# A change to a kernel

A Trainium2 kernel in Tile. Each change is traced through the code before it is run; then its result is given, and at the end why.

## The inputs

From the reference program:

~~~python
D_MODEL = 2048
BATCH = 1
SEQ = 512
DEPTH = 2
EPS = 1e-6
GLA_HEADS = 4
GLA_DK = D_MODEL // 16
GLA_DV = D_MODEL // 8
GLA_LOWRANK = 16
GLA_TAU = 16.0
GLA_CHUNK = 64
FOX_HEADS = 8
FOX_DH = D_MODEL // 16
FOX_W = FOX_HEADS * FOX_DH
FOX_BLOCK = 128
S5_WIDTH = D_MODEL
S5_GROUP_CH = 16
S5_GROUPS = S5_WIDTH // S5_GROUP_CH
S5_STATE = 64
N_EVEN = (DEPTH + 1) // 2
N_ODD = DEPTH // 2
AB_SIZES = (GLA_HEADS * GLA_DK, GLA_HEADS * GLA_DK, GLA_HEADS * GLA_DV, GLA_LOWRANK, GLA_HEADS * GLA_DV,
            FOX_W, FOX_W, FOX_W, FOX_HEADS, FOX_W)
AB_IN = sum(AB_SIZES)
MIX_W = GLA_HEADS * GLA_DV + FOX_W
NORM_EPS = 1e-6
BLOCK = 128
LRU_WIDTH = 1024
LRU_BLOCKS = 8
LRU_BLOCK_DIM = LRU_WIDTH // LRU_BLOCKS
CONV_WIDTH = 4
LRU_C = 8.0
SWA_Q_HEADS = 16
SWA_KV_HEADS = 2
SWA_HEAD_DIM = 64
SWA_GROUP = SWA_Q_HEADS // SWA_KV_HEADS
SWA_WIDTH = SWA_Q_HEADS * SWA_HEAD_DIM
SWA_KV_WIDTH = SWA_KV_HEADS * SWA_HEAD_DIM
WINDOW = 128
EVEN_IN = sum(EVEN_SPLITS)
MLA_V = 128
def setup_inputs(seed=0):
    out = dict(first_inputs(seed))
    for name, value in second_inputs(seed + 1).items():
        if name != "x":
            out[name + "_2"] = value
    return out
def setup_inputs(seed=0):
    import zlib
    import numpy as np
    out = dict(_drawn_inputs(seed))
    spreads = {}
    factors = {'ab_norm_g': 5.398,
     'gla_alpha_b': 8.0,
     'gla_head_g': 8.0,
     'fox_f_b': 4.986,
     'c_norm_g': 8.0,
     's5_lambda_re': 64.0,
     's5_lambda_im': 35.216,
     's5_log_step': 36.8,
     's5_b_re': 49.52,
     's5_b_im': 49.832,
     's5_c_re': 49.848,
     's5_c_im': 49.424,
     'glu_b': 8.0,
     'final_norm_g': 4.814,
     'l0_gate_x_b_2': 24.819,
     'l0_gate_a_b_2': 38.659,
     'l0_sinks_2': 8.0,
     'l1_q_norm_2': 8.0,
     'l1_kv_norm_2': 8.0,
     'l1_lambda_q1_2': 8.0,
     'l1_lambda_q2_2': 3.821,
     'l1_subln_2': 29.61}
    for name, (base, spread) in spreads.items():
        noise = np.random.default_rng([zlib.crc32(name.encode()), seed]).standard_normal(out[name].shape)
        drawn = base * np.exp(spread * noise) if base else spread * noise
        out[name] = __import__('jax').numpy.asarray(drawn.astype(out[name].dtype))
    for name, factor in factors.items():
        out[name] = (out[name] * factor).astype(out[name].dtype)
    return out
~~~

## The kernel

This version passes the check below. Parts that the changes do not touch are left out, as marked.

~~~python
import math
from contextlib import ExitStack, contextmanager
import numpy as np
import concourse.bacc as bacc
import concourse.bass as bass
import concourse.tile as tile
from concourse import mybir
from concourse.bass_utils import run_bass_kernel_spmd
F32 = mybir.dt.float32
F32R = mybir.dt.float32r
BF16 = mybir.dt.bfloat16
I32 = mybir.dt.int32
U8 = mybir.dt.uint8
AF = mybir.ActivationFunctionType
ALU = mybir.AluOpType
AX = mybir.AxisListType
PSUM = bass.MemoryType.PSUM
DRAM = bass.MemoryType.DRAM
P = 128
S = 512
D = 2048
KT = D // P
EPS = 1e-6
NEG = -1e30
LEVELS = (1, 2, 4, 8, 16, 32, 64)
LAMBDA_INIT = 0.8 - 0.6 * math.exp(-0.3)
def shape_constants():
# ... lines 28 to 30 left out
    prev = np.where(i[None, :] <= i[:, None], np.float32(NEG), np.float32(0)).astype(np.float32)
    half = 32
    freq = np.power(np.float32(10000.0), -np.arange(half, dtype=np.float32) / np.float32(half)).astype(np.float32)
    ang = (np.arange(S, dtype=np.float32)[None, :] * freq[:, None]).astype(np.float32)
    cos, sin = np.cos(ang).astype(np.float32), np.sin(ang).astype(np.float32)
# ... lines 36 to 39 left out
    for s in LEVELS:
        q = np.arange(64)
        blk, off = q // s, q % s
        kb, ko = i // (2 * s), i % (2 * s)
        masks.append((kb[:, None] == blk[None, :]) & (ko[:, None] < s))
    lm = np.concatenate(masks + [np.eye(P, dtype=bool)], 1).astype(np.float32)
    return {
# ... lines 47 to 50 left out
COLS = (("ab_g", "ab_norm_g"), ("head_g", "gla_head_g"), ("alpha_b", "gla_alpha_b"), ("c_g", "c_norm_g"),
# ... lines 52 to 54 left out
def layout(inputs):
# ... lines 56 to 58 left out
    for name, key in COLS:
        if key in a:
            v = a.pop(key).reshape(-1, P)
            cols.append(v)
            where[name] = (n, len(v))
            n += len(v)
# ... lines 65 to 72 left out
        bc = np.zeros((16, 2, 64, 896), b.dtype)
# ... lines 74 to 84 left out
class Net:
    def __init__(self, nc, tc, ctx, I, col):
# ... lines 87 to 89 left out
        self.cp = en(tc.tile_pool(name="cp", bufs=1))
        self.sp = en(tc.tile_pool(name="sp", bufs=1))
        self.pp = en(tc.tile_pool(name="pp", bufs=1, space=PSUM))
        self.dp = en(tc.tile_pool(name="dp", bufs=1, space=DRAM))
        self.BUFS = dict(wraw=3, whl=4, ha=8, hb=3, hc=4, vs=4, wk=4, wt=2, ge=2, pt=2, bc=2, tk=4, sm=8, smb=2,
                         rawa=8, rawb=8, hl=16)
        self.PSB = dict(pj=4, sc=2, tr=1, po=1)
        self.dma = nc.sync
        self.setup()
    def name(self, tag):
        self.n += 1
        return f"{tag}{self.n}"
    def t(self, tag, shape, dtype=F32):
        return self.sp.tile(shape, dtype, name=self.name(tag), tag=tag, bufs=self.BUFS.get(tag, 1))
    def wk(self, tag="wk"):
        return self.t(tag, [P, S])
    def ps(self, tag):
        return self.pp.tile([P, S], F32, name=self.name(tag), tag=tag, bufs=self.PSB[tag])
    def hd(self, tag, dtype=F32):
        return self.t(tag, [P, S], dtype)
    def raw(self, kt):
        return self.hd("rawa" if kt < 8 else "rawb")
    def act(self, out, in_, func=AF.Copy, **kw):
        return self.nc.scalar.activation(out, in_, func, **kw)
    def tt(self, out, a, b, op, eng=None):
        return (eng or self.nc.vector).tensor_tensor(out, a, b, op=op)
    def stt(self, out, a, s, b, op0, op1, **kw):
        return self.nc.vector.scalar_tensor_tensor(out, a, s, b, op0=op0, op1=op1, **kw)
    def ts(self, out, a, s1, s2=None, op0=ALU.mult, op1=None, eng=None):
        e = eng or self.nc.vector
        if op1 is None:
            return e.tensor_scalar(out, a, s1, None, op0=op0)
        return e.tensor_scalar(out, a, s1, s2, op0=op0, op1=op1)
    def mm(self, out, l, r, start=True, stop=True):
        return self.nc.tensor.matmul(out, l, r, start=start, stop=stop)
    def tr(self, out, in_):
        k = in_.shape[0]
        return self.nc.tensor.transpose(out, in_, self.ident[:k, :k])
    @contextmanager
    def after(self, instructions):
        with ExitStack() as st:
            for i in instructions:
                st.enter_context(self.tc.issue_after(i.ins))
            yield
    def setup(self):
        nc, I, cp = self.nc, self.I, self.cp
        self.ident = cp.tile([P, P], F32, name="ident")
        self.dma.dma_start(self.ident, I["cf"][:, 0:128])
        stage = self.t("wk", [P, S])
        self.dma.dma_start(stage[:, 0:384], I["cf"][:, 128:512])
        self.identb = cp.tile([P, P], BF16, name="identb")
        nc.vector.tensor_copy(self.identb, self.ident)
        self.maskb = cp.tile([P, 3, P], BF16, name="maskb")
        nc.vector.tensor_copy(self.maskb.rearrange("p a b -> p (a b)"), stage[:, 0:384])
        self.ones = cp.tile([P, 1], F32, name="ones")
        nc.vector.memset(self.ones, 1.0)
        self.onesr = cp.tile([P, P], F32R, name="onesr")
        self.act(self.onesr, self.ones.to_broadcast([P, P]))
        self.mhalf = cp.tile([P, 4], F32, name="mhalf")
        nc.gpsimd.memset(self.mhalf, -0.5)
        n = I["cols"].shape[1]
        self.cols = cp.tile([P, n], F32, name="cols")
        with self.tc.high_priority(offset=2000):
            nc.scalar.dma_start(self.cols, I["cols"])
    def c(self, name, i=0):
        o = self.col[name][0] + i
        return self.cols[:, o:o + 1]
    def cs(self, name):
        o, n = self.col[name]
        return self.cols[:, o:o + n]
    def split(self, dst_hi, dst_lo, src, g=None):
        if g is None:
            self.act(dst_hi, src)
            self.tt(dst_lo, src, dst_hi.bitcast(F32), ALU.subtract)
        else:
            self.act(dst_hi, src, scale=g)
            self.stt(dst_lo, src, g, dst_hi.bitcast(F32), ALU.mult, ALU.subtract)
    def split_all(self, raws, gname=None, perm=False):
        out = []
        for kt, src in enumerate(raws):
            h = self.t("hl", [P, 2, S], F32R)
            hi, lo = h[:, 0], h[:, 1]
            if perm:
                src = src.rearrange("p (n t) -> p t n", t=4)
                hi = hi.rearrange("p (t n) -> p t n", t=4)
                lo = lo.rearrange("p (t n) -> p t n", t=4)
            self.split(hi, lo, src, gname and gname(kt))
            out.append(h)
        return lambda kt, part: out[kt][:, part]
    CW = 256
    def wpiece(self, src, k0, n, ncol):
        shape = [2, self.CW] if ncol <= self.CW else [1, ncol]
        with self.tc.high_priority(offset=600):
            raw = self.t("wraw", [P] + shape)
            src(k0, n, raw)
            whl = self.t("whl", [P, 2] + shape, F32R)
            self.split(whl[:, 0, 0:n, 0:ncol], whl[:, 1, 0:n, 0:ncol], raw[:, 0:n, 0:ncol])
        return whl
    def wcols(self, w, *segs):
        def src(k0, n, dst):
            o = 0
            for c0, wd in segs:
                self.dma.dma_start(dst[:, 0:n, o:o + wd],
                                   w[k0 * P:(k0 + n) * P, c0:c0 + wd].rearrange("(k p) f -> p k f", p=P))
                o += wd
        return src
    PARTS = ((0, 0), (0, 1), (1, 0))
    def chunkF(self, h, nk, src, ncol, evac):
        nf = ncol // P
        pts = [self.ps("pj") for _ in range(nf)]
        for k0 in range(0, nk, 2):
            n = min(2, nk - k0)
            whl = self.wpiece(src, k0, n, ncol)
            for f in range(nf):
                fs = slice(f * P, (f + 1) * P)
                for j in range(n):
                    kt = k0 + j
                    for m, (a, b) in enumerate(self.PARTS):
                        self.mm(pts[f], whl[:, a, j, fs], h(kt, b),
                                start=(kt == 0 and m == 0), stop=(kt == nk - 1 and m == 2))
                if k0 + n == nk:
                    evac(f, pts[f])
    def chunkT(self, h, nk, src, ncol, evac):
        pts = [self.ps("pj") for t in range(4)]
        step = 2 if ncol <= self.CW else 1
        for k0 in range(0, nk, step):
            n = min(step, nk - k0)
            whl = self.wpiece(src, k0, n, ncol)
            for t in range(4):
                tsl = slice(t * P, (t + 1) * P)
                for j in range(n):
                    kt = k0 + j
                    for m, (a, b) in enumerate(self.PARTS):
                        self.mm(pts[t][:, 0:ncol], h(kt, a)[:, tsl], whl[:, b, j, 0:ncol],
                                start=(kt == 0 and m == 0), stop=(kt == nk - 1 and m == 2))
                if k0 + n == nk:
                    evac(t, pts[t][:, 0:ncol])
    def projF(self, h, nk, w, c0, ncol, evac):
        for o in range(0, ncol, self.CW):
            self.chunkF(h, nk, self.wcols(w, (c0 + o, min(self.CW, ncol - o))), min(self.CW, ncol - o),
                        lambda f, ps, o=o: evac(o // P + f, ps))
    def bcast(self, tok, bc=None, tag="tr"):
        parts = self.t("tk", [P, 2, 4], F32R)
        self.split(parts[:, 0], parts[:, 1], tok)
        pb = self.ps(tag)
        for i in range(2):
            dg = self.hd("wt", F32R)
            self.tt(dg.rearrange("p (t m) -> p t m", t=4),
                    self.ident.unsqueeze(1).to_broadcast([P, 4, P]),
                    parts[:, i].bitcast(F32).unsqueeze(2).to_broadcast([P, 4, P]), ALU.mult)
            self.mm(pb, self.onesr, dg, start=(i == 0), stop=(i == 1))
        if bc is None:
            bc = self.t("bc", [P, S])
        self.act(bc, pb)
        return bc
    def colsum(self, accs, perm=False, tag="tr"):
        accs = accs if isinstance(accs, list) else [accs]
        pt = self.ps(tag)
        for t in range(4):
            for i, acc in enumerate(accs):
                av = acc.rearrange("p (n t) -> p t n", t=4) if perm else acc.rearrange("p (t n) -> p t n", t=4)
                self.mm(pt[:, t:t + 1], av[:, t], self.ones, start=(i == 0), stop=(i == len(accs) - 1))
        return pt[:, 0:4]
    def rsqrt(self, ss, dim, mul=None):
        m = self.t("tk", [P, 4])
        if mul is None:
            self.ts(m, ss, 1.0 / dim, EPS, ALU.mult, ALU.add)
        else:
            self.stt(m, ss, 1.0 / dim, mul, ALU.mult, ALU.mult)
            self.ts(m, m, EPS, None, ALU.add)
        r = self.t("tk", [P, 4])
        self.nc.gpsimd.tensor_tensor(r, m, self.mhalf, op=ALU.pow)
        return r
    def sumsq(self, raws):
        acc = self.t("acc", [P, S])
        for kt, r in enumerate(raws):
            self.square_into(acc, r, kt == 0)
        return acc
    def square_into(self, acc, x, first):
        if first:
            self.act(acc, x, AF.Square)
        else:
            q = self.wk("wt")
            self.act(q, x, AF.Square)
            self.tt(acc, acc, q, ALU.add, eng=self.nc.gpsimd)
    def silu2(self, ps, bc, out=None):
        g = self.wk("ge")
        self.tt(g, ps, bc, ALU.mult)
        th = self.wk("ge")
        self.act(th, g, AF.Tanh, scale=0.5)
        out = th if out is None else out
        self.stt(out, th, 1.0, g, ALU.add, ALU.mult)
        return out
    def new_mix(self):
        self.mix, self.first = [None] * KT, {}
    def mixt(self, kt):
        if self.mix[kt] is None:
            self.mix[kt] = self.raw(kt)
        return self.mix[kt]
    def gate(self, kt0, bc):
        def evac(f, ps):
            m = self.mixt(kt0 + f)
            if kt0 + f in self.first:
                s2 = self.silu2(ps, bc)
                self.stt(m, s2, 0.5, m, ALU.mult, ALU.mult)
            else:
                self.first[kt0 + f] = True
                self.silu2(ps, bc, m)
        return evac
    def put(self, kt, o, col=None, row=None):
        m = self.mixt(kt)
        gated = kt in self.first
        self.first[kt] = True
        if col is not None:
            dst = self.wk() if gated else m
            self.stt(dst, o, col, row, ALU.mult, ALU.mult)
            o = dst
        elif not gated:
            self.act(m, o)
        if gated:
            self.stt(m, o, 0.5, m, ALU.mult, ALU.mult)
    def load_x(self, x):
        raws, self.xd = [], []
        for kt in range(KT):
            self.xd.append(x[kt * P:(kt + 1) * P])
            r = self.raw(kt)
            with self.tc.high_priority(offset=540 - 8 * kt):
                self.dma.dma_start(r, self.xd[kt])
            raws.append(r)
        return raws
    def store_x(self, kt, r):
        d = self.dp.tile([P, S], F32, name=self.name("xd"), tag=f"xd{kt}", bufs=2)
        self.dma.dma_start(d, r)
        self.xd[kt] = d
    def w_out(self, h, w, perm=False, fac=None, fold=None, store=True, beside=None):
        raws = []
        accs = [self.t("acc", [P, S])]
        acc2 = self.t("acc2", [P, S]) if fold else None
# ... lines 328 to 355 left out
        return raws, accs, acc2
    def norm(self, acc, perm=False):
        tok = self.rsqrt(self.colsum(acc, perm, "sc"), D)
        return tok, self.bcast(tok, tag="sc")
    def final_out(self, raws, acc, gname, out):
        bc = self.norm(acc)[1]
        for kt, r in enumerate(raws):
            o = self.hd(("ha", "hc")[kt % 2])
            if kt % 3 == 1:
                self.act(r, r, scale=self.c(gname, kt))
                self.tt(o, r, bc, ALU.mult, eng=self.nc.gpsimd)
            else:
                self.stt(o, r, self.c(gname, kt), bc, ALU.mult, ALU.mult)
            (self.nc.sync if kt % 2 else self.nc.scalar).dma_start(out[kt * P:(kt + 1) * P], o)
    def transpose_into(self, pt, t, probs, n, eng):
        pb = self.ps("tr")
        for a in range(n):
            self.tr(pb[:, a * P:(a + 1) * P], probs[:, a * P:(a + 1) * P])
        o = t * (t + 1) // 2 * P
        if eng:
            self.act(pt[:, o:o + n * P], pb[:, 0:n * P])
        else:
            self.nc.vector.tensor_copy(pt[:, o:o + n * P], pb[:, 0:n * P])
    def softmax_tile(self, n, scores, scale, bias=None, rowmul=None):
        w = n * P
        pb = self.ps("sc")
        scores(pb[:, 0:w])
        st = self.t("sm", [P, 4])
        mx, nm, sums, r = [st[:, i:i + 1] for i in range(4)]
        pr = self.wk()
        if bias is None:
            self.nc.vector.tensor_reduce(mx, pb[:, 0:w], axis=AX.X, op=ALU.max)
            self.ts(nm, mx, -scale)
            self.act(pr[:, 0:w], pb[:, 0:w], AF.Exp, scale=scale, bias=nm, accum_out=sums)
        else:
            self.nc.vector.tensor_tensor_reduce(
                out=pr[:, 0:w], in0=pb[:, 0:w], in1=bias[:, 0:w], scale=scale, scalar=-3e38,
                op0=ALU.add, op1=ALU.max, accum_out=mx)
            self.ts(nm, mx, -1.0)
            self.act(pr[:, 0:w], pr[:, 0:w], AF.Exp, bias=nm, accum_out=sums)
        self.nc.vector.reciprocal(r, sums)
        return pr, r
    def causal_scores(self, t, pairs):
        def scores(pb):
            w = pb.shape[1]
            for i, (q, k) in enumerate(pairs):
                self.mm(pb, q[:, t * P:(t + 1) * P], k[:, 0:w], start=(i == 0), stop=False)
            self.mm(pb[:, w - P:w], self.identb, self.maskb[:, 1], start=False, stop=True)
        return scores
    def pv(self, pt, v):
        po = self.ps("po")
        for t in range(4):
            o = t * (t + 1) // 2 * P
            for kt in range(t + 1):
                self.mm(po[:, t * P:(t + 1) * P], v(kt), pt[:, o + kt * P:o + (kt + 1) * P],
                        start=(kt == 0), stop=(kt == t))
        return po
    def layer_ab(self, raws, beside=None):
# ... lines 414 to 416 left out
        tok, bc = self.norm(self.sumsq(raws))
# ... lines 418 to 423 left out
        def ev_q(f, ps):
            gq[f] = self.hd("ha")
            self.stt(gq[f], ps, dh ** -0.5, bc, ALU.mult, ALU.mult)
        def ev_k(f, ps):
            gk[f] = self.hd("ha")
            self.tt(gk[f], ps, bc, ALU.mult)
# ... lines 430 to 437 left out
        fb = self.cp.tile([40, 1], F32, name="fb")
# ... lines 439 to 441 left out
        def ev_v(slab):
            def e(t, ps):
                self.act(slab[:, t], ps[:, 0:256], scale=tok[:, t:t + 1])
            return e
        def gla_v(hh):
            gv[hh] = self.t("vs", [P, 4, 256])
            self.chunkT(h, KT, self.wcols(w, (ov + 256 * hh, 256)), 256, ev_v(gv[hh]))
# ... lines 449 to 452 left out
        def ev_n(t, ps):
            for a, b, n in ((0, 256, 16), (32, 272, 8)):
                self.ts(sn[:, t, a:a + n], ps[:, b:b + n], tok[:, t:t + 1])
            self.tr(pn[0:40, t * P:(t + 1) * P], sn[:, t])
            ev_v(gv[0])(t, ps)
# ... lines 458 to 463 left out
        for hh in range(4):
# ... lines 465 to 476 left out
        order.append(self.act(zf[zr], zf[zr], AF.Exp, scale=-1.0))
# ... lines 478 to 480 left out
        for hh in range(4):
# ... lines 482 to 486 left out
        cd = self.dp.tile([8, S], F32, name="cdecay")
        self.dma.dma_start(cd, zf[zr])
        B = lmt[:, 144:176].rearrange("p (h c) -> p h c", h=4)
        for hh in range(4):
            nc.vector.tensor_copy(B[:, hh], gb[hh][:, 63::64])
        OF = lmt[:, 176:272].rearrange("p (l h c) -> p l h c", l=3, h=4)
# ... lines 493 to 506 left out
        def gla_scores(hh):
            q, k, b = gq[hh], gk[hh], gb[hh]
            at = self.t("pt", [P, 1280])
            AD = at[:, 0:512]
# ... lines 511 to 572 left out
            ats[hh] = at
        def gla_out(hh):
            at = ats[hh]
            AD, A1, A2 = at[:, 0:512], at[:, 512:768], at[:, 768:1280]
# ... lines 577 to 598 left out
        def fox_in(g2):
            q, k = [None] * 2, [None] * 2
            def mk(lst):
                def e(f, ps):
                    lst[f] = self.hd("ha")
                    self.tt(lst[f], ps, bc, ALU.mult)
                return e
            self.projF(h, KT, w, fq + g2 * 256, 256, mk(q))
            self.projF(h, KT, w, fk + g2 * 256, 256, mk(k))
            v = self.t("vs", [P, 4, 256])
            self.chunkT(h, KT, self.wcols(w, (fv + g2 * 256, 256)), 256, ev_v(v))
            foxes[g2] = q, k, v
# ... lines 611 to 624 left out
        def gates(kt0, n):
            self.projF(h, KT, w, (og + kt0 * P) if kt0 < 8 else (fg + (kt0 - 8) * P), n * P, self.gate(kt0, bc))
        beside = beside or (lambda i: None)
        def gla_q(i):
            self.projF(h, KT, w, oq + 256 * i, 256, lambda f, ps: ev_q(2 * i + f, ps))
            self.projF(h, KT, w, ok + 256 * i, 256, lambda f, ps: ev_k(2 * i + f, ps))
# ... lines 631 to 659 left out
    def s5_params(self):
        nc, I, A = self.nc, self.I, ALU
        H = 64
        slab = self.t("vs", [P, 16, H])
        used = [0]
        def T(n):
            used[0] += 1
            return slab[:, used[0] - 1]
# ... lines 668 to 678 left out
        self.tt(a, lr, st, A.mult, eng=g)
        self.tt(th, li, st, A.mult, eng=g)
# ... lines 681 to 697 left out
        self.tt(s2, s2, s2, A.mult, eng=g)
        self.ts(s2, s2, 2.0, eng=g)
# ... lines 700 to 706 left out
        self.ts(t, em, 1.0, None, A.add, eng=g)
        self.ts(k, a, -1.0, None, A.is_ge, eng=g)
        nc.vector.copy_predicated(mag, k.bitcast(I32), t)
        M = self.t("vs", [P, 13, H])
        N = [M[:, i] for i in range(13)]
        L = lambda m, part: N[2 * (m - 1) + part]
        x, y = T("x"), T("y")
        self.tt(L(1, 0), mag, co, A.mult, eng=g)
        self.tt(L(1, 1), mag, si, A.mult, eng=g)
        def cmul(dr, di, ar, ai, br, bi):
            self.tt(x, ar, br, A.mult, eng=g)
            self.tt(y, ai, bi, A.mult, eng=g)
            self.tt(dr, x, y, A.subtract, eng=g)
            self.tt(x, ar, bi, A.mult, eng=g)
            self.tt(y, ai, br, A.mult, eng=g)
            self.tt(di, x, y, A.add, eng=g)
# ... lines 723 to 726 left out
        self.tt(nr, em, co, A.mult, eng=g)
        self.tt(nr, nr, s2, A.subtract, eng=g)
        ni = L(1, 1)
        self.tt(x, lr, lr, A.mult, eng=g)
        self.tt(y, li, li, A.mult, eng=g)
        self.tt(den, x, y, A.add, eng=g)
        nc.vector.reciprocal(den, den)
        self.tt(x, nr, lr, A.mult, eng=g)
        self.tt(y, ni, li, A.mult, eng=g)
        self.tt(x, x, y, A.add, eng=g)
        self.tt(N[8], x, den, A.mult, eng=g)
        self.tt(x, ni, lr, A.mult, eng=g)
        self.tt(y, nr, li, A.mult, eng=g)
        self.tt(x, x, y, A.subtract, eng=g)
        self.tt(N[9], x, den, A.mult, eng=g)
        W = self.t("hc", [P, 2, 3, H])
        for s_ in range(3):
            cmul(W[:, 0, s_], W[:, 1, s_], N[8], N[9], L(3 - s_, 0), L(3 - s_, 1))
        self.wtab = self.dp.tile([16, 2, 4, 2, 4, 64], F32, name="s5w")
        for half in range(2):
# ... lines 747 to 759 left out
        self.tt(x, mag, mag, A.mult, eng=g)
        self.tt(N[10], x, x, A.mult, eng=g)
# ... lines 762 to 798 left out
        tb = self.dp.tile([16, P, 236], F32, name="s5tab")
# ... lines 800 to 810 left out
    def s5_batch_params(self, b):
        nc, I, A = self.nc, self.I, ALU
        g = nc.gpsimd
        M = self.t("smb", [P, 40])
        self.dma.dma_start(M, self.s5tab[b][:, 196:236])
        X1 = self.t("vs", [P, 1024])
        Y = self.t("vs", [P, 1024])
        u0, u1, X3 = Y[:, 512:768], Y[:, 768:1024], X1[:, 896:1008]
        BP = X1[:, 0:256].rearrange("p (i q c) -> p i q c", i=2, q=4)
        CP = X1[:, 256:384].rearrange("p (i q c) -> p i q c", i=2, q=4)
        BT = X1[:, 384:896].rearrange("p (i f) -> p i f", i=2)
        WT = Y[:, 0:512].rearrange("p (i f) -> p i f", i=2)
# ... lines 823 to 826 left out
        d = [self.dp.tile(sh, F32, name=self.name("s5d")) for sh in ([P, 2, 256], [P, 2, S], [4, P, 64])]
        self.s5d.append(d)
        Z = self.t("wt", [P, S])
# ... lines 830 to 841 left out
        GG = self.t("ha", [P, 2, 256])
# ... lines 843 to 852 left out
        BB = self.t("ha", [P, 4, 4, 32])
# ... lines 854 to 870 left out
    def s5_batch(self, b, U, dbc, z):
# ... lines 872 to 876 left out
        H = (slice(0, 64), slice(64, 128))
# ... lines 878 to 894 left out
        self.tt(v4(u[0]), av(0), bv(0), A.mult, eng=g)
        self.tt(v4(u[1]), av(1), bv(1), A.mult, eng=g)
        self.tt(C, u[0], u[1], A.subtract, eng=g)
        self.tt(v4(u[0]), av(0), bv(1), A.mult, eng=g)
        self.tt(v4(u[1]), av(1), bv(0), A.mult, eng=g)
        self.tt(Sn, u[0], u[1], A.add, eng=g)
# ... lines 901 to 904 left out
        UT = self.t("fac" if b % 2 else "acc", [P, S])
# ... lines 906 to 923 left out
        v3 = lambda ap: ap.rearrange("p (q n) -> p q n", q=4)
        lo = lambda ap: v3(ap)[:, :, 0:P - 1]
        hi = lambda ap: v3(ap)[:, :, 1:P]
        xs, b1 = [self.wk("wt"), self.wk("wt")], self.t("acc2", [P, S])
        for x in xs:
            g.memset(v3(x)[:, :, 0:1], 0.0)
        self.tt(hi(xs[0]), lo(a1), lo(C), A.mult)
        self.tt(lo(b1), lo(a3), lo(Sn), A.mult)
        self.tt(hi(xs[1])[H[0]], hi(xs[0])[H[1]], lo(b1)[H[1]], A.subtract, eng=g)
        self.tt(hi(xs[0])[H[0]], hi(xs[0])[H[0]], lo(b1)[H[0]], A.subtract, eng=g)
        self.tt(lo(a1), lo(a1), lo(Sn), A.mult)
        self.tt(lo(a3), lo(a3), lo(C), A.mult)
        for i in range(2):
            self.tt(hi(xs[i])[H[1]], lo(a1)[H[i]], lo(a3)[H[i]], A.add, eng=g)
        py = self.ps("po")
        for q in range(4):
            self.mm(py[:, pq(q)], UT[:, pq(q)], M0[:, q].rearrange("p g f -> p (g f)"), stop=False)
            for i in range(2):
                self.mm(py[:, q * P + 64 * i:q * P + 64 * i + 64], xs[i][:, pq(q)],
                        G[:, i * 256 + q * 64:i * 256 + q * 64 + 64], start=False, stop=(i == 1))
        du = a1
        v8 = lambda ap: ap.rearrange("p (h t c) -> p h t c", h=8, t=4)
# ... lines 946 to 958 left out
    def layer_c(self, raws, acc):
        nc, I = self.nc, self.I
        w = I["c_w_in"][0]
        tok, bc = self.norm(acc, perm=True)
        h = self.split_all(raws, lambda k: self.c("c_g", k), perm=True)
        zr = [None] * KT
        gd = [self.dp.tile([P, S], F32, name=f"gated{i}") for i in range(KT)]
        running = []
        def advance(new=None):
            if new is not None:
                next(new)
                running.append(new)
            if len(running) > (new is not None):
                next(running.pop(0), None)
        def states(c_):
            us = self.t("vs", [P, 2, S])
            uv = us.rearrange("p b (h t c) -> p (b h) t c", h=8, t=4)
            def ev_u(t, ps):
                self.act(uv[:, :, t], ps.rearrange("p (h c) -> p h c", c=16), scale=tok[:, t:t + 1])
            self.chunkT(h, KT, self.wcols(w, (c_ * 256, 256)), 256, ev_u)
            dbc = self.t("cst", [P, 256])
            self.dma.dma_start(dbc, I["s5_d"][0:1, c_ * 256:(c_ + 1) * 256].to_broadcast([P, 256]))
            for b in range(2):
                kt = 2 * c_ + b
                zr[kt] = self.raw(kt)
                advance(self.s5_batch(kt, us[:, b], dbc[:, b * P:(b + 1) * P], zr[kt]))
        def gates(c_):
            def ev_g(f, ps):
                s2 = self.silu2(ps, bc)
                self.dma.dma_start(gd[2 * c_ + f], s2)
            self.projF(h, KT, w, D + c_ * 256, 256, ev_g)
        states(0)
        states(1)
# ... lines 992 to 997 left out
        h = self.split_all(zr)
        hb = self.t("smb", [P, 16])
        self.ts(hb, self.cs("glu_b"), 0.5)
        def ev_z(kt, ps):
            sg = self.wk()
            self.dma.dma_start(sg, gd[kt])
            th = self.wk("ge")
            self.act(th, ps, AF.Tanh, scale=0.5, bias=hb[:, kt:kt + 1])
            z = zr[kt]
            self.stt(th, th, 1.0, z, ALU.add, ALU.mult)
            self.stt(z, th, 0.25, sg, ALU.mult, ALU.mult)
        self.projF(h, KT, I["glu_w"][0], 0, D, ev_z)
        return self.split_all(zr)
    def layer_even(self, raws, tok, bc):
# ... lines 1012 to 1014 left out
        consts = self.t("smb", [P, 48])
        hb, kap, sink = consts[:, 0:16], consts[:, 16:32], consts[:, 32:48]
        self.ts(hb[:, 0:8], self.cs("gx_b"), 0.5)
        self.ts(hb[:, 8:16], self.cs("ga_b"), 0.5)
        lam = self.cs("lam")
        self.act(kap[:, 0:8], lam, AF.Abs)
# ... lines 1021 to 1027 left out
        lru = {}
        def lru_in(gi):
            gwt = self.hd(("cst", "lm")[gi % 2])
            gw = [gwt[:, 0:256], gwt[:, 256:512]]
            for i, nm in enumerate(("l0_gate_x_w_2", "l0_gate_a_w_2")):
                self.dma.dma_start(gw[i].rearrange("p (n e) -> p n e", n=2), I[nm][2 * gi:2 * gi + 2].rearrange("n d e -> d n e"))
            cs = []
            def ev_x(f, ps):
                kt = 2 * gi + f
                x = self.wk("ge")
                self.tt(x, ps, bc, ALU.mult)
                c_ = self.hd("hc")
                cw = lambda j: self.c("conv_w", 8 * j + kt)
                self.ts(c_, x, cw(3), self.c("conv_b", kt), ALU.mult, ALU.add)
                for lag in (1, 2, 3):
                    self.stt(c_[:, lag:], x[:, 0:S - lag], cw(3 - lag), c_[:, lag:], ALU.mult, ALU.add)
                cs.append(c_)
            self.projF(h, KT, w, gi * 256, 256, ev_x)
            lru[gi] = gw, cs
        def lru_group(gi):
            gw, cs = lru[gi]
            slab = self.t("vs", [P, 2, S])
            aa = []
            for f, c_ in enumerate(cs):
                kt = 2 * gi + f
                pi, pa = self.ps("pj"), self.ps("pj")
                self.mm(pi, gw[0][:, f * P:(f + 1) * P], c_)
                self.mm(pa, gw[1][:, f * P:(f + 1) * P], c_)
                ti, ta = self.wk("wt"), self.wk("wt")
                self.act(ti, pi, AF.Tanh, scale=0.5, bias=hb[:, kt:kt + 1])
                self.act(ta, pa, AF.Tanh, scale=0.5, bias=hb[:, 8 + kt:9 + kt])
                self.stt(c_, ti, 1.0, c_, ALU.add, ALU.mult)
                a = self.hd("hc")
                self.act(a, ta, AF.Exp, scale=kap[:, kt:kt + 1], bias=kap[:, kt:kt + 1])
                self.act(ti, ta, AF.Tanh, scale=kap[:, 8 + kt:9 + kt], bias=kap[:, 8 + kt:9 + kt])
                self.act(ta, a, AF.Square)
                self.stt(slab[:, f], ta, 1.0, ti, ALU.add, ALU.mult)
                aa.append(a)
            self.act(slab, slab, AF.Sqrt)
            for f in range(2):
                self.stt(cs[f], cs[f], 0.5, slab[:, f], ALU.mult, ALU.mult)
                m = self.mixt(2 * gi + f)
                self.first[2 * gi + f] = True
                nc.vector.tensor_tensor_scan(m, aa[f], cs[f], 0.0, op0=ALU.mult, op1=ALU.add)
        kd = [self.hd("hb"), self.hd("hb")]
        vt = self.hd("hb")
        def ev_kv(f, ps):
            if f == 0:
                for kv in range(2):
                    for half in range(2):
                        ks, hs = slice(64 * kv, 64 * kv + 64), slice(64 * half, 64 * half + 64)
                        self.tt(kd[kv][hs], ps[ks], bc[ks], ALU.mult)
            else:
                vf = self.wk("wt")
                self.tt(vf, ps, bc, ALU.mult)
                pt = self.ps("tr")
                for t in range(4):
                    self.tr(pt[:, t * P:(t + 1) * P], vf[:, t * P:(t + 1) * P])
                self.act(vt, pt)
        self.projF(h, KT, w, 3072, 256, ev_kv)
        nc.scalar.dma_start(sink, I["l0_sinks_2"].rearrange("(a b) -> a b", a=1).to_broadcast([P, 16]))
        scale = 64 ** -0.5
        mb = self.maskb.rearrange("p a b -> p (a b)")
        def pair(j, q):
            kv = j // 4
            po = self.ps("po")
            for tp in range(2):
                pT2 = self.t("pt", [P, 2, S])
                pTs = [pT2[:, 0], pT2[:, 1]]
                for hf in range(2):
                    hs = slice(64 * hf, 64 * hf + 64)
                    sk = sink[:, 2 * j + hf:2 * j + hf + 1]
                    pb = self.ps("sc")
                    for a in range(2):
                        t = 2 * tp + a
                        o = a * 256
                        if t:
                            self.mm(pb[:, o:o + 256], self.identb, mb[:, 0:256], stop=False)
                            self.mm(pb[:, o:o + 256], q[hs, t * P:(t + 1) * P], kd[kv][hs, (t - 1) * P:(t + 1) * P], start=False)
                        else:
                            self.mm(pb[:, 0:P], self.identb, mb[:, 256:384])
                            self.mm(pb[:, P:256], self.identb, mb[:, 128:256], stop=False)
                            self.mm(pb[:, P:256], q[hs, 0:P], kd[kv][hs, 0:P], start=False)
                    p3 = pb.rearrange("p (a b) -> p a b", a=2)
                    st = self.t("sm", [P, 8])
                    mx, nm, sm, es = [st[:, 2 * i:2 * i + 2] for i in range(4)]
                    nc.vector.tensor_reduce(mx, p3, axis=AX.X, op=ALU.max)
                    self.ts(mx, mx, scale, sk, ALU.mult, ALU.max)
                    self.ts(nm, mx, -1.0)
                    pr = self.wk()
                    r3 = pr.rearrange("p (a b) -> p a b", a=2)
                    for a in range(2):
                        self.act(r3[:, a], p3[:, a], AF.Exp, scale=scale, bias=nm[:, a:a + 1], accum_out=sm[:, a:a + 1])
                    self.act(es, nm, AF.Exp, bias=sk)
                    self.tt(sm, sm, es, ALU.add)
                    nc.vector.reciprocal(sm, sm)
                    for a in range(2):
                        self.ts(r3[:, a], r3[:, a], sm[:, a:a + 1])
                    first = 0 if tp else 1
                    pt = self.ps("tr")
                    for a in range(first, 4):
                        self.tr(pt[:, a * P:(a + 1) * P], pr[:, a * P:(a + 1) * P])
                    pT = pTs[hf]
                    self.act(pT[:, first * P:S], pt[:, first * P:S])
                for a in range(2):
                    t = 2 * tp + a
                    kts = [(t - 1, 2 * a), (t, 2 * a + 1)] if t else [(0, 1)]
                    for i, (kt, blk) in enumerate(kts):
                        for hf in range(2):
                            self.mm(po[64 * hf:64 * hf + 64, t * P:(t + 1) * P], vt[:, kt * P + 64 * kv:kt * P + 64 * kv + 64],
                                    pTs[hf][:, blk * P:(blk + 1) * P], start=(i == 0), stop=(i == len(kts) - 1))
            self.put(8 + j, po)
        q = [None] * 8
        def ev_q(f, ps):
            q[f] = self.hd("ha")
            self.tt(q[f], ps, bc, ALU.mult)
        def q_in(gi):
            self.projF(h, KT, w, 2048 + gi * 256, 256, lambda f, ps: ev_q(2 * gi + f, ps))
        def gates(i):
            self.projF(h, KT, w, 1024 + i * 256, 256, self.gate(2 * i, bc))
            self.projF(h, KT, w, 3328 + i * 256, 256, self.gate(8 + 2 * i, bc))
        q_in(0)
        for gi in range(4):
            lru_in(gi)
            for j in range(2):
                pair(2 * gi + j, q[2 * gi + j])
            if gi < 3:
                q_in(gi + 1)
            else:
                gates(0)
            lru_group(gi)
        for i in range(1, 4):
            gates(i)
        return self.split_all(self.mix)
    def layer_odd(self, raws, tok, bc):
        nc, I = self.nc, self.I
        w = I["l1_w_in_2"]
        h = self.split_all(raws, lambda k: self.c("norms", 16 + k))
        lv = self.wk("wt")
        for i, nm in enumerate(("q1", "k1", "q2", "k2")):
            nc.scalar.dma_start(lv[:, i * 64:(i + 1) * 64],
                                I[f"l1_lambda_{nm}_2"].rearrange("(a b) -> a b", a=1).to_broadcast([P, 64]))
# ... lines 1170 to 1174 left out
        self.act(lt[:, 0:2], lt[:, 0:2], AF.Exp)
        self.tt(lt[:, 2:3], lt[:, 1:2], lt[:, 0:1], ALU.subtract)
        self.ts(lt[:, 2:3], lt[:, 2:3], -LAMBDA_INIT, None, ALU.add)
        nlam = lt[:, 2:3]
# ... lines 1179 to 1181 left out
        for i in range(2):
            nc.scalar.dma_start(rope[i], I["rope"][:, i])
        def rotate(x):
            sw = self.wk("wt")
            for i in range(4):
                o = (i ^ 1) * 32
                self.act(sw[i * 32:i * 32 + 32], x[o:o + 32])
            self.tt(sw, sw, rope[1], ALU.mult, eng=nc.gpsimd)
            self.tt(x, x, rope[0], ALU.mult)
            self.tt(x, x, sw, ALU.add)
        part2 = lambda tag: (self.hd(tag, F32R), self.hd(tag, F32R))
        ckv = [part2("rawb") for _ in range(4)]
        cq = [part2("rawa") for _ in range(2)]
        tl = [self.t("vs", [P, 2, S], F32R) for _ in range(2)]
        cq += [(x[:, 0], x[:, 1]) for x in tl]
        cq += [part2("hc") for _ in range(2)]
        def latent(dst, acc_, f, ps, gname):
            x = self.wk()
            self.tt(x, ps, bc, ALU.mult)
            self.square_into(acc_, x, f == 0)
            self.split(dst[f][0], dst[f][1], x, self.c(gname, f))
        acc_kv = self.hd("hb")
        self.projF(h, KT, w, 768, 512, lambda f, ps: latent(ckv, acc_kv, f, ps, "kv_norm"))
        kv_tok = self.rsqrt(self.colsum(acc_kv), 512)
        kv_bc = self.bcast(kv_tok, self.t("acc2", [P, S]))
        acc_q = self.hd("hb")
        self.projF(h, KT, w, 0, 768, lambda f, ps: latent(cq, acc_q, f, ps, "q_norm"))
        kr = self.hd("hb")
        def ev_kr(f, ps):
            self.tt(kr, ps, bc, ALU.mult)
            rotate(kr)
        self.chunkF(h, KT, self.wcols(w, (1280, 64), (1280, 64)), P, ev_kr)
        q_tok = self.rsqrt(self.colsum(acc_q), 768)
        q_bc = self.bcast(q_tok, self.t("fac", [P, S]))
        hkv = lambda kt, part: ckv[kt][part]
        hq = lambda kt, part: cq[kt][part]
        self.new_mix()
        def into(lst, fac, tag="ha"):
            def e(f, ps):
                lst[f] = self.hd(tag)
                self.tt(lst[f], ps, fac, ALU.mult)
            return e
        def into_v(v, fac):
            def e(t, ps):
                self.act(v[:, t], ps, scale=fac[:, t:t + 1])
            return e
        wk_, wq_ = I["l1_w_ukv_2"], I["l1_w_uq_2"]
        def mla_group(gi):
            hs = range(2 * gi, 2 * gi + 2)
            kn, qn, qr = [None] * 2, [None] * 2, [None]
            self.chunkF(hkv, 4, self.wcols(wk_, *[(256 * i, P) for i in hs]), 256, into(kn, kv_bc))
            v = self.t("vs", [P, 4, 256])
            self.chunkT(hkv, 4, self.wcols(wk_, *[(256 * i + P, P) for i in hs]), 256, into_v(v, kv_tok))
            self.chunkF(hq, 6, self.wcols(wq_, *[(192 * i, P) for i in hs]), 256, into(qn, q_bc))
            self.chunkF(hq, 6, self.wcols(wq_, *[(192 * i + P, 64) for i in hs]), P, into(qr, q_bc, "hb"))
            rotate(qr[0])
            for f in range(2):
                half = slice(64 * f, 64 * f + 64)
                pt = self.t("pt", [P, 1280])
                for t in range(4):
                    pr, r = self.softmax_tile(
                        t + 1, self.causal_scores(t, [(qn[f], kn[f]), (qr[0][half], kr[half])]), 192 ** -0.5)
                    wd = (t + 1) * P
                    self.ts(pr[:, 0:wd], pr[:, 0:wd], r)
                    self.transpose_into(pt, t, pr, t + 1, t % 2)
                po = self.pv(pt, lambda kt: v[:, kt, f * P:(f + 1) * P])
                self.put(2 * gi + f, po)
        def diff_group(gi):
            q, k = [None] * 2, [None] * 2
            self.projF(h, KT, w, 2368 + gi * 256, 256, into(q, bc))
            self.projF(h, KT, w, 3392 + gi * 256, 256, into(k, bc))
            v = self.t("vs", [P, 4, 256])
            self.chunkT(h, KT, self.wcols(w, (4416 + gi * 256, 256)), 256, into_v(v, tok))
            for f in range(2):
                pt = self.t("pt", [P, 1280])
                for t in range(4):
                    wd = (t + 1) * P
                    both = []
                    for comp in range(2):
                        cs_ = slice(64 * comp, 64 * comp + 64)
                        both.append(self.softmax_tile(t + 1, self.causal_scores(t, [(q[f][cs_], k[f][cs_])]), 64 ** -0.5))
                    (p0, r0), (p1, r1) = both
                    self.tt(r1, r1, nlam, ALU.mult)
                    self.ts(p1[:, 0:wd], p1[:, 0:wd], r1)
                    self.stt(p0[:, 0:wd], p0[:, 0:wd], r0, p1[:, 0:wd], ALU.mult, ALU.add)
                    self.transpose_into(pt, t, p0, t + 1, t % 2)
                po = self.pv(pt, lambda kt: v[:, kt, f * P:(f + 1) * P])
                sq = self.wk("wt")
                self.act(sq, po, AF.Square)
                rb = self.bcast(self.rsqrt(self.colsum(sq), P))
                self.put(8 + 2 * gi + f, po, sub, rb)
        def gates(kt0, n):
            self.projF(h, KT, w, (1344 + kt0 * P) if kt0 < 8 else (5440 + (kt0 - 8) * P), n * P, self.gate(kt0, bc))
        gates(0, 2)
        mla_group(0)
        gates(2, 2)
        for i in range(1, 4):
            mla_group(i)
        for i in range(4):
            diff_group(i)
            if i < 2:
                gates(4 + 2 * i, 2)
        gates(8, 8)
        return self.split_all(self.mix)
def emit(nc, tc, I, col, out, layers=("ab", "c", "even", "odd")):
    with ExitStack() as ctx:
        net = Net(nc, tc, ctx, I, col)
        raws = net.load_x(I["x"])
        tok = bc = fac = acc2 = None
        second = "even" in layers or "odd" in layers
        last = layers[-1]
        end = lambda name: dict(store=False) if name == last else {}
        def params(o):
            if o == 0:
                net.s5_params()
            else:
                for b in range(16 * (o - 1) // 11, min(16, 16 * o // 11)):
                    net.s5_batch_params(b)
        if "ab" in layers:
            h = net.layer_ab(raws, beside=params if "c" in layers else None)
            raws, acc, _ = net.w_out(h, I["ab_w_out"][0], beside=params if "c" in layers else None, **end("ab"))
        else:
            acc = net.sumsq(raws)
        if "c" in layers:
            if "ab" not in layers:
                net.s5_params()
                for b in range(16):
                    net.s5_batch_params(b)
            h = net.layer_c(raws, acc)
            raws, acc, acc2 = net.w_out(h, I["c_w_out"][0], perm=True, fold="fin_g" if second else None, **end("c"))
        if second:
            if acc2 is not None:
                t1 = net.rsqrt(net.colsum(acc), D)
                fac = net.bcast(t1, net.t("fac", [P, S]))
                sq = net.t("tk", [P, 4])
                net.tt(sq, t1, t1, ALU.mult)
                tok = net.rsqrt(net.colsum(acc2), D, mul=sq)
                net.tt(tok, tok, t1, ALU.mult)
                bc = net.bcast(tok)
            else:
                tok, bc = net.norm(acc)
            if "even" in layers:
                h = net.layer_even(raws, tok, bc)
                raws, acc, _ = net.w_out(h, I["l0_w_out_2"], fac=fac, **end("even"))
                fac = None
                tok, bc = net.norm(acc) if "odd" in layers else (None, None)
            if "odd" in layers:
                h = net.layer_odd(raws, tok, bc)
                raws, acc, _ = net.w_out(h, I["l1_w_out_2"], fac=fac, **end("odd"))
        net.final_out(raws, acc, "fin2" if second else "fin_g", out)
def kernel(**inputs):
    nc = bacc.Bacc("TRN2", target_bir_lowering=False, num_devices=1)
    arrays, col = layout(inputs)
    arrays = {f"in_{k}_dram": v for k, v in arrays.items()}
    I = {k[3:-5]: nc.dram_tensor(k, v.shape, mybir.dt.from_np(v.dtype), kind="ExternalInput").ap() for k, v in arrays.items()}
    out = nc.dram_tensor("out_0_dram", (D, S), F32, kind="ExternalOutput").ap()
    with tile.TileContext(nc, schedule_with_timeline_sim=True) as tc:
        emit(nc, tc, I, col, out)
    r = run_bass_kernel_spmd(nc, [arrays], core_ids=[0])
    return np.ascontiguousarray(np.asarray(r.results[0]["out_0_dram"]).T)[None]
~~~

## The check

Each version is built for the chip and then run in the instruction-level simulator with its race detector on. The run must end, and the outputs must be finite and agree with the reference within bounds. A version can fail by a data race, a semaphore race, a deadlock, NaN or inf, wrong values, a read of memory that it has not written, or a refusal by the build. The simulator fills memory that was never written with NaN and refuses most reads of bytes that still belong to an earlier tile. Tile gives a tile its slot at its first write; tiles of one tag take their slots in the order in which the code first writes them, while other ready work may be reordered; a deadlock over slots is found when the kernel is built.

## Change 1, to the kernel above

~~~diff
--- before.py
+++ after.py
@@ -164,6 +164,23 @@
         else:
             self.act(dst_hi, src, scale=g)
             self.stt(dst_lo, src, g, dst_hi.bitcast(F32), ALU.mult, ALU.subtract)
+    HALF = (slice(0, 64), slice(64, 128))
+    def stack_q(self, x, tags):
+        out = [self.hd(tag, F32R) for tag in tags]
+        for i, h in enumerate(self.HALF):
+            self.act(out[i][h], x[h])
+            self.tt(out[i][self.HALF[1 - i]], x[h], out[i][h].bitcast(F32), ALU.subtract, eng=self.nc.gpsimd)
+        return out
+    def stack_k(self, x, tags):
+        out = [self.hd(tag, F32R) for tag in tags]
+        for i, h in enumerate(self.HALF):
+            for h2 in self.HALF:
+                self.act(out[i][h2], x[h])
+            self.tt(out[2][h], x[h], out[i][h].bitcast(F32), ALU.subtract, eng=self.nc.gpsimd)
+        return out
+    def stacked(self, i, q, k, lo):
+        h = self.HALF[i]
+        return [(q, k), (q[h], lo[h])]
     def split_all(self, raws, gname=None, perm=False):
         out = []
         for kt, src in enumerate(raws):
@@ -1069,14 +1086,18 @@
                 m = self.mixt(2 * gi + f)
                 self.first[2 * gi + f] = True
                 nc.vector.tensor_tensor_scan(m, aa[f], cs[f], 0.0, op0=ALU.mult, op1=ALU.add)
-        kd = [self.hd("hb"), self.hd("hb")]
+        kd = [self.hd("hb", F32R), self.hd("hb", F32R)]
+        kl = [self.hd("acc", F32R), self.hd("acc2", F32R)]
         vt = self.hd("hb")
         def ev_kv(f, ps):
             if f == 0:
+                x = self.wk("wt")
+                self.tt(x, ps, bc, ALU.mult)
                 for kv in range(2):
-                    for half in range(2):
-                        ks, hs = slice(64 * kv, 64 * kv + 64), slice(64 * half, 64 * half + 64)
-                        self.tt(kd[kv][hs], ps[ks], bc[ks], ALU.mult)
+                    for hs in self.HALF:
+                        ks = self.HALF[kv]
+                        self.act(kd[kv][hs], x[ks])
+                        self.tt(kl[kv][hs], x[ks], kd[kv][ks].bitcast(F32), ALU.subtract, eng=nc.gpsimd)
             else:
                 vf = self.wk("wt")
                 self.tt(vf, ps, bc, ALU.mult)
@@ -1095,7 +1116,6 @@
                 pT2 = self.t("pt", [P, 2, S])
                 pTs = [pT2[:, 0], pT2[:, 1]]
                 for hf in range(2):
-                    hs = slice(64 * hf, 64 * hf + 64)
                     sk = sink[:, 2 * j + hf:2 * j + hf + 1]
                     pb = self.ps("sc")
                     for a in range(2):
@@ -1103,11 +1123,13 @@
                         o = a * 256
                         if t:
                             self.mm(pb[:, o:o + 256], self.identb, mb[:, 0:256], stop=False)
-                            self.mm(pb[:, o:o + 256], q[hs, t * P:(t + 1) * P], kd[kv][hs, (t - 1) * P:(t + 1) * P], start=False)
+                            for i, (l, r) in enumerate(self.stacked(hf, q[hf], kd[kv], kl[kv])):
+                                self.mm(pb[:, o:o + 256], l[:, t * P:(t + 1) * P], r[:, (t - 1) * P:(t + 1) * P], start=False, stop=(i == 1))
                         else:
                             self.mm(pb[:, 0:P], self.identb, mb[:, 256:384])
                             self.mm(pb[:, P:256], self.identb, mb[:, 128:256], stop=False)
-                            self.mm(pb[:, P:256], q[hs, 0:P], kd[kv][hs, 0:P], start=False)
+                            for i, (l, r) in enumerate(self.stacked(hf, q[hf], kd[kv], kl[kv])):
+                                self.mm(pb[:, P:256], l[:, 0:P], r[:, 0:P], start=False, stop=(i == 1))
                     p3 = pb.rearrange("p (a b) -> p a b", a=2)
                     st = self.t("sm", [P, 8])
                     mx, nm, sm, es = [st[:, 2 * i:2 * i + 2] for i in range(4)]
@@ -1139,8 +1161,9 @@
             self.put(8 + j, po)
         q = [None] * 8
         def ev_q(f, ps):
-            q[f] = self.hd("ha")
-            self.tt(q[f], ps, bc, ALU.mult)
+            x = self.wk()
+            self.tt(x, ps, bc, ALU.mult)
+            q[f] = self.stack_q(x, ("ha", "ha"))
         def q_in(gi):
             self.projF(h, KT, w, 2048 + gi * 256, 256, lambda f, ps: ev_q(2 * gi + f, ps))
         def gates(i):
@@ -1206,10 +1229,12 @@
         kv_bc = self.bcast(kv_tok, self.t("acc2", [P, S]))
         acc_q = self.hd("hb")
         self.projF(h, KT, w, 0, 768, lambda f, ps: latent(cq, acc_q, f, ps, "q_norm"))
-        kr = self.hd("hb")
+        kr, krl = self.hd("hb", F32R), self.hd("acc", F32R)
         def ev_kr(f, ps):
-            self.tt(kr, ps, bc, ALU.mult)
-            rotate(kr)
+            x = self.wk()
+            self.tt(x, ps, bc, ALU.mult)
+            rotate(x)
+            self.split(kr, krl, x)
         self.chunkF(h, KT, self.wcols(w, (1280, 64), (1280, 64)), P, ev_kr)
         q_tok = self.rsqrt(self.colsum(acc_q), 768)
         q_bc = self.bcast(q_tok, self.t("fac", [P, S]))
@@ -1228,28 +1253,38 @@
         wk_, wq_ = I["l1_w_ukv_2"], I["l1_w_uq_2"]
         def mla_group(gi):
             hs = range(2 * gi, 2 * gi + 2)
-            kn, qn, qr = [None] * 2, [None] * 2, [None]
+            kn, qn, qr = [None] * 2, [None] * 2, []
+            def ev_qr(f, ps):
+                x = self.wk()
+                self.tt(x, ps, q_bc, ALU.mult)
+                rotate(x)
+                qr.extend(self.stack_q(x, ("hb", "hb")))
             self.chunkF(hkv, 4, self.wcols(wk_, *[(256 * i, P) for i in hs]), 256, into(kn, kv_bc))
             v = self.t("vs", [P, 4, 256])
             self.chunkT(hkv, 4, self.wcols(wk_, *[(256 * i + P, P) for i in hs]), 256, into_v(v, kv_tok))
             self.chunkF(hq, 6, self.wcols(wq_, *[(192 * i, P) for i in hs]), 256, into(qn, q_bc))
-            self.chunkF(hq, 6, self.wcols(wq_, *[(192 * i + P, 64) for i in hs]), P, into(qr, q_bc, "hb"))
-            rotate(qr[0])
+            self.chunkF(hq, 6, self.wcols(wq_, *[(192 * i + P, 64) for i in hs]), P, ev_qr)
             for f in range(2):
-                half = slice(64 * f, 64 * f + 64)
                 pt = self.t("pt", [P, 1280])
                 for t in range(4):
                     pr, r = self.softmax_tile(
-                        t + 1, self.causal_scores(t, [(qn[f], kn[f]), (qr[0][half], kr[half])]), 192 ** -0.5)
+                        t + 1, self.causal_scores(t, [(qn[f], kn[f])] + self.stacked(f, qr[f], kr, krl)), 192 ** -0.5)
                     wd = (t + 1) * P
                     self.ts(pr[:, 0:wd], pr[:, 0:wd], r)
                     self.transpose_into(pt, t, pr, t + 1, t % 2)
                 po = self.pv(pt, lambda kt: v[:, kt, f * P:(f + 1) * P])
                 self.put(2 * gi + f, po)
         def diff_group(gi):
-            q, k = [None] * 2, [None] * 2
-            self.projF(h, KT, w, 2368 + gi * 256, 256, into(q, bc))
-            self.projF(h, KT, w, 3392 + gi * 256, 256, into(k, bc))
+            qk = [None] * 4
+            def ev_qk(i):
+                def e(f, ps):
+                    x = self.wk()
+                    self.tt(x, ps, bc, ALU.mult)
+                    qk[2 * i + f] = (self.stack_k(x, ("ha", "ha", "hc")) if f else self.stack_q(x, ("ha", "ha")))
+                return e
+            for i in range(2):
+                hh = 2 * gi + i
+                self.chunkF(h, KT, self.wcols(w, (2368 + hh * P, P), (3392 + hh * P, P)), 256, ev_qk(i))
             v = self.t("vs", [P, 4, 256])
             self.chunkT(h, KT, self.wcols(w, (4416 + gi * 256, 256)), 256, into_v(v, tok))
             for f in range(2):
@@ -1258,8 +1293,9 @@
                     wd = (t + 1) * P
                     both = []
                     for comp in range(2):
-                        cs_ = slice(64 * comp, 64 * comp + 64)
-                        both.append(self.softmax_tile(t + 1, self.causal_scores(t, [(q[f][cs_], k[f][cs_])]), 64 ** -0.5))
+                        q, k = qk[2 * f], qk[2 * f + 1]
+                        both.append(self.softmax_tile(
+                            t + 1, self.causal_scores(t, self.stacked(comp, q[comp], k[comp], k[2])), 64 ** -0.5))
                     (p0, r0), (p1, r1) = both
                     self.tt(r1, r1, nlam, ALU.mult)
                     self.ts(p1[:, 0:wd], p1[:, 0:wd], r1)
~~~

### Trace

1. Hunks in order.
- New helpers `stack_q`, `stack_k` and `stacked` make F32R tiles [128,512]. ScalarE writes the rounded halves and GpSimd writes the residuals.
- Even layer, `kd`: dtype becomes F32R (tag `hb`). New `kl` takes tags `acc` and `acc2`. `ev_kv` gains a `wt` tile `x`, and its f==0 loops are rewritten.
- Even layer, `pair`: one score matmul becomes two, into the same `sc` tile. `hs` is removed.
- Even `ev_q`: a `wk` tile, then two `ha` tiles per pair of heads instead of one.
- Odd layer: `kr` becomes F32R (`hb`), and `krl` (tag `acc`) is new.
- `mla_group`: `qr` becomes two `hb` tiles, and three score matmuls replace two before the mask.
- `diff_group`: q and k come from one chunk per head. Tags are `ha`, `ha` for q and `ha`, `ha`, `hc` for k.

2. `stack_q`, i=0: `self.act(out[0][0:64], x[0:64])` writes the high part. GpSimd then writes `out[0][64:128] = x[0:64] - out[0][0:64]`. For i=1 the high part is at 64:128 and the residual at 0:64. Is every input half written before the GpSimd read? It reads `out[i][h]`, the half that the preceding `act` has just filled, so yes. Both inputs start at the same partition. The operands are all in SBUF, so GpSimd's lack of PSUM access (the Trainium skill, PSUM page) is not touched.

3. `stack_k`, i=1: both `act` calls of the `h2` loop run first, filling `out[1][0:64]` and `out[1][64:128]` from `x[64:128]`. Only after that inner loop does `self.tt(out[2][h], x[h], out[i][h]...)` read `out[1][64:128]`. The subtract stands outside the `h2` loop, so its input exists.

4. Algebra of `stacked(i, q, k, lo)`. The pair `(q, k)` contracts 128 partitions: q_hi·k_hi in one half, q_lo·k_hi in the other. The pair `(q[h], lo[h])` contracts 64 partitions at `HALF[i]`, where `q[i]` holds the high part, giving q_hi·k_lo. Only q_lo·k_lo is dropped, as `PARTS` also drops it. `k[comp]` must hold the high part of half `comp` twice, and step 3 shows that it does.

5. Even `ev_kv`, f==0, by hand. `x` is fully written by `self.tt(x, ps, bc, ALU.mult)`.
- kv=0, so `ks` = 0:64. Trip hs=0:64: `act` writes kd[0][0:64], and the subtract reads x[0:64] and kd[0][0:64], which is written. Trip hs=64:128: `act` writes kd[0][64:128], and the subtract reads kd[0][0:64] again, also written.
- kv=1, so `ks` = 64:128. Trip hs=0:64: `self.act(kd[kv][hs], x[ks])` writes kd[1][0:64]. Then `self.tt(kl[kv][hs], x[ks], kd[kv][ks].bitcast(F32), ...)` reads kd[1][64:128].

Who has written kd[1][64:128] by then? Its only writer is the `act` of the next trip, hs=64:128, which stands later in the code. Unlike `stack_k`, the subtract here is inside the half loop.

6. Can scheduling repair that? Dependencies follow the traced order. The read precedes the write, so the later `act` is ordered after the subtract as a write-after-read. kd[1] received its slot at its first write, the `act` on 0:64. Partitions 64:128 of that `hb` slot therefore hold either never-written bytes or those of an earlier `hb` tile. Which of the two depends on left-out uses of `hb`. Either is a read of memory that this tile has not written. It happens on every schedule, before any `pair`.

7. Remaining even-layer places. In `pair`, t=0: the first 128 columns get the single mask matmul. Columns 128:256 open with `stop=False`, then two matmuls with `start=False`, the last with `stop=(i == 1)`. For t=1..3 the slice `(t-1)*P:(t+1)*P` has 256 columns, matching the output. The second pair's operands both start at partition 64·hf, so their row groups agree. The group closes once and stays in one `sc` bank.

8. Slots in the even layer. `hb` has 3: kd[0], kd[1], vt. `ha` has 8: `q_in(0)` takes 4 and `q_in(1)` takes 4. `q_in(2)` needs slots whose readers are pairs 0 and 1, emitted earlier. `acc` and `acc2` were consumed by `colsum` before `layer_even` in `emit`, and the next `acc` comes in `w_out` after the pairs. No circular wait is visible here.

9. Odd layer, `hb`: acc_kv, acc_q and kr fill 3. The two qr tiles of group 0 take the slots that acc_kv and acc_q release after their `colsum`. Group 1 then waits for group 0's score matmuls. Does the tight `rawa` count clash with this? `cq` holds 4 `rawa` slots, and mix 0..3 take the other 4. mix[4] is first written by `put` in group 2, so it needs `cq` freed, hence group 3's `hq` matmuls run ahead. Those matmuls write `pj` and need no `hb` slot. Only the later evacuation `ev_qr` needs `wk` and `hb`, so the release of `cq` does not depend on qr of group 2 being free. The suspected cycle is not shown.

10. `krl` (tag `acc`) is written by `split` in `ev_kr`, in full, before the groups. The next `acc` is in `w_out`. `rotate(x)` works on a plain F32 `wk` tile. In `diff_group`, each head takes 2+2 `ha` and 1 `hc`, so two heads take 8 `ha` and 2 `hc`. The four `hc` slots of `cq` are free once the mla projections finish. `chunkF` with segments (q, k) gives f=0 to q and f=1 to k, and `qk[2 * i + f]` agrees with the later `qk[2 * f]` and `qk[2 * f + 1]`.

11. Weighing. The helpers, the accumulation flags and the odd layer close. The slot cycle of step 9 is only a residual risk, partly because `w_out` and part of `layer_odd` are left out. The certain fault is step 5: for kv=1, hs=0:64, GpSimd reads kd[1][64:128] before its only writer. The forecast is that the simulator stops there, or meets its unwritten fill, as a read of memory not written by this tile. NaN in kl[1] would be only a consequence.

Verdict before the run: it reads memory that it has not written, or goes out of bounds (chance of passing: 3 in 100).

### Result

The version read memory that it had not written, or went out of bounds.

~~~text
RuntimeError: Attempt to read data for sbuf tensor hb2605_16686 (id: 2143) accessed memory that's potentially conflicting with
  - hb2016_13275 (line 103, 
~~~

## Trying a fix

Step 5 found this fault. Tile hb2605_16686 (id 2143) is likely kd[1], whose half 64:128 is read before its write. The message gives hb2016_13275 as the conflicting tile, likely the slot's earlier holder; line 103 belongs to that cut-off entry.

~~~diff
--- before.py
+++ after.py
@@ -1098,4 +1098,5 @@
                         ks = self.HALF[kv]
                         self.act(kd[kv][hs], x[ks])
+                    for hs in self.HALF:
                         self.tt(kl[kv][hs], x[ks], kd[kv][ks].bitcast(F32), ALU.subtract, eng=nc.gpsimd)
             else:
~~~

Both halves of `kd[kv]` are now written before either subtract, so `kd[kv][ks]` exists for kv=0 and kv=1, and `kl[kv]` still gets both residual halves. `stack_q` and `stack_k` already have that order. No tile or byte is added. The remaining risk is a fault hidden behind this one: a slot cycle in the odd layer over `hb`, `hc` or `acc`, where some lines are left out. None is visible, so a pass is likely. Chance of passing: 88 in 100.

The patched version passed the check.

The patched version passed the whole check, so the check found no second fault behind the first; it was not run on a chip. The patch changes only the order of the writes and reads in `ev_kv`, and for kv=0 every read already had its writer, so the pass bears out that the refused tile is `kd[1]`. The patch cures the fault and gives up no part of the change; for kv=0 the new order was not needed. The forecast's "`stack_q` and `stack_k` already have that order" holds for `stack_k` only. `stack_q` subtracts inside its loop, safely, since it reads `out[i][h]`, the half just written. No other printed place needs mending.

## Why change 1 failed

The rule that decides is the check's own: most reads of bytes that still belong to an earlier tile are refused, the GpSimd subtract's among them. The order of the read and the write comes from the code. Before the change, `ev_kv` computed each half of `kd` from `ps` and `bc` and never read `kd` back, so the order of the halves did not matter.

On a chip (not run) the subtract would take stale bytes, leaving `kl[1][0:64]` wrong. `lo[h]` feeds it to the hf=0 scores of pairs 4 to 7, and no later line rewrites it.

The trace in hindsight. Step 5 decided it by unrolling kv=1, hs=0:64, and step 6 rightly ordered the later `act` after the read. Step 6 left open whether the bytes were unwritten or an earlier tile's; the message settles this as an earlier `hb` tile. Step 1 is wrong in one detail that decides nothing: `stacked` makes no tile and only returns pairs of operands; the tiles are made by `stack_q` and `stack_k`. Steps 8 and 9 recount correctly: four `ha` tiles per `q_in`, three `hb` before the first `qr`, and four `rawa` slots in `cq`. Step 9 closed only as "not shown", and step 11 kept it as a risk because `w_out` and part of `layer_odd` are left out. The patched version keeps those odd-layer lines and passed, so that risk did not materialise.

To carry over. When a residual is computed inside the loop that fills the halves of a tile, unroll each source and destination half and check that the half read, which may differ from the one just written, already has its writer.
